# Meta-token columns of the normalised activations turned, scaled and split apart from the sequence tokens, with the start-up order of the engines rearranged

A Trainium2 kernel in raw Bass, reviewed for correctness before it was run.

## The reference

~~~python
import jax, jax.numpy as jnp
from jax import lax
import numpy as np
D_MODEL = 2048
BATCH = 1
SEQ = 256
DEPTH = 1
CHUNK = 64
N_META = 16
ATT_HEADS = 16
ATT_HEAD_DIM = 128
ATT_WIDTH = ATT_HEADS * ATT_HEAD_DIM
CONV_WIDTH = D_MODEL
CONV_GROUPS = 16
CONV_K = 3
Q_BLOCK = 128
EPS = 1e-6
_IN_SIZES = (ATT_WIDTH, ATT_WIDTH, ATT_WIDTH, ATT_HEADS, ATT_WIDTH,
             CONV_WIDTH, CONV_WIDTH, CONV_WIDTH, CONV_WIDTH, D_MODEL, D_MODEL)
N_IN = 4 * ATT_WIDTH + ATT_HEADS + 4 * CONV_WIDTH + 2 * D_MODEL
kernel_name = "fox_shortconv_gated_hybrid_block"
def _split_points():
    pts, acc = [], 0
    for s in _IN_SIZES[:-1]:
        acc += s
        pts.append(acc)
    return pts
def rmsnorm(x, g):
    xf = x.astype(jnp.float32)
    y = xf * lax.rsqrt(jnp.mean(xf * xf, axis=-1, keepdims=True) + EPS)
    return (y * g.astype(jnp.float32)).astype(x.dtype)
def forgetting_attention(q, k, v, log_f):
    b, l, h, dh = q.shape
    nb = l // Q_BLOCK
    c = jnp.cumsum(log_f, axis=1).transpose(0, 2, 1)
    scale = dh ** -0.5
    kpos = jnp.arange(l)
    q_blocks = q.reshape(b, nb, Q_BLOCK, h, dh).transpose(1, 0, 3, 2, 4)
    c_blocks = c.reshape(b, h, nb, Q_BLOCK).transpose(2, 0, 1, 3)
    starts = jnp.arange(nb) * Q_BLOCK
    def one_block(args):
        q_blk, c_blk, start = args
        s = jnp.einsum('bhqd,bkhd->bhqk', q_blk, k).astype(jnp.float32) * scale
        s = s + (c_blk[..., None] - c[:, :, None, :])
        qpos = start + jnp.arange(Q_BLOCK)
        causal = kpos[None, :] <= qpos[:, None]
        p = jax.nn.softmax(jnp.where(causal, s, -jnp.inf), axis=-1)
        return jnp.einsum('bhqk,bkhd->bqhd', p.astype(v.dtype), v)
    out = lax.map(one_block, (q_blocks, c_blocks, starts))
    return out.transpose(1, 0, 2, 3, 4).reshape(b, l, h * dh)
def short_conv(u, w):
    l = u.shape[1]
    up = jnp.pad(u, ((0, 0), (CONV_K - 1, 0), (0, 0)))
    out = up[:, 0:l] * w[0]
    for j in range(1, CONV_K):
        out = out + up[:, j:j + l] * w[j]
    return out
def hybrid_layer(x, norm_g, w_in, b_f, conv_w, w_att_o, w_conv_o, w_out):
    b, l, _ = x.shape
    h = rmsnorm(x, norm_g)
    proj = jnp.einsum('bld,dn->bln', h, w_in)
    (q, k, v, f_logit, z_att, u, gate_b, gate_c, z_conv,
     m_att, m_conv) = jnp.split(proj, _split_points(), axis=-1)
    heads = lambda t: t.reshape(b, l, ATT_HEADS, ATT_HEAD_DIM)
    log_f = jax.nn.log_sigmoid((f_logit + b_f).astype(jnp.float32))
    o_att = forgetting_attention(heads(q), heads(k), heads(v), log_f)
    y_att = jnp.einsum('blc,cd->bld', o_att * jax.nn.silu(z_att), w_att_o)
    o_conv = gate_b * short_conv(gate_c * u, conv_w)
    y_conv = jnp.einsum('blc,cd->bld', o_conv * jax.nn.silu(z_conv), w_conv_o)
    merged = jax.nn.sigmoid(m_att) * y_att + jax.nn.sigmoid(m_conv) * y_conv
    return x + jnp.einsum('bld,de->ble', merged, w_out)
def setup_inputs(seed: int = 0) -> dict:
    key = jax.random.key(seed)
    ks = jax.random.split(key, 11)
    f32 = jnp.float32
    x = jax.random.normal(ks[0], (BATCH, SEQ, D_MODEL), f32)
    meta_tokens = jax.random.normal(ks[1], (N_META, D_MODEL), f32)
    norm_gain = 1.0 + 0.01 * jax.random.normal(ks[2], (DEPTH, D_MODEL), f32)
    w_in = jax.random.normal(ks[3], (DEPTH, D_MODEL, N_IN), f32) * D_MODEL ** -0.5
    b_f = (jnp.linspace(1.0, 6.0, ATT_HEADS, dtype=f32)[None, :]
           + 0.1 * jax.random.normal(ks[4], (DEPTH, ATT_HEADS), f32))
    conv_w = jax.random.normal(ks[5], (DEPTH, CONV_K, CONV_WIDTH), f32) * CONV_K ** -0.5
    w_att_o = jax.random.normal(ks[6], (DEPTH, ATT_WIDTH, D_MODEL), f32) * ATT_WIDTH ** -0.5
    w_conv_o = jax.random.normal(ks[7], (DEPTH, CONV_WIDTH, D_MODEL), f32) * CONV_WIDTH ** -0.5
    w_out = jax.random.normal(ks[8], (DEPTH, D_MODEL, D_MODEL), f32) * D_MODEL ** -0.5
    final_gain = 1.0 + 0.01 * jax.random.normal(ks[9], (D_MODEL,), f32)
    return {"x": x, "meta_tokens": meta_tokens, "norm_gain": norm_gain, "w_in": w_in,
            "b_f": b_f, "conv_w": conv_w, "w_att_o": w_att_o, "w_conv_o": w_conv_o,
            "w_out": w_out, "final_gain": final_gain}
def reference(x, meta_tokens, norm_gain, w_in, b_f, conv_w, w_att_o, w_conv_o, w_out, final_gain):
    b = x.shape[0]
    l_real = N_META + x.shape[1]
    l_pad = -(-l_real // Q_BLOCK) * Q_BLOCK
    meta = jnp.broadcast_to(meta_tokens.astype(x.dtype)[None], (b, N_META, D_MODEL))
    hdn = jnp.concatenate([meta, x], axis=1)
    hdn = jnp.pad(hdn, ((0, 0), (0, l_pad - l_real), (0, 0)))
    for i in range(DEPTH):
        hdn = hybrid_layer(hdn, norm_gain[i], w_in[i], b_f[i], conv_w[i],
                           w_att_o[i], w_conv_o[i], w_out[i])
    hdn = rmsnorm(hdn, final_gain)
    return hdn[:, N_META:l_real]
_drawn_inputs = setup_inputs
def setup_inputs(seed=0):
    import zlib
    import numpy as np
    out = dict(_drawn_inputs(seed))
    spreads = {}
    factors = {}
    for name, (base, spread) in spreads.items():
        noise = np.random.default_rng([zlib.crc32(name.encode()), seed]).standard_normal(out[name].shape)
        drawn = base * np.exp(spread * noise) if base else spread * noise
        out[name] = __import__('jax').numpy.asarray(drawn.astype(out[name].dtype))
    for name, factor in factors.items():
        out[name] = (out[name] * factor).astype(out[name].dtype)
    return out
~~~

## The kernel before

This version passed the check below.

Parts that the change does not touch are left out, as marked.

~~~python
from contextlib import ExitStack
import concourse.bass as bass
from concourse import mybir
F32 = mybir.dt.float32
F32R = mybir.dt.float32r
ALU = mybir.AluOpType
ACT = mybir.ActivationFunctionType
AX = mybir.AxisListType
P = 128
D = 2048
SEQ = 256
META = 16
TOK = META + SEQ
HEADS = 16
DH = 128
TAPS = 3
EPS = 1e-6
SCALE = DH ** -0.5
NEG = -1e30
KT = D // P
PAIRS = KT // 2
CONV_TOK = SEQ + TAPS - 1
COL_Q, COL_K, COL_V, COL_F = 0, D, 2 * D, 3 * D
COL_Z = COL_F + HEADS
COL_U, COL_GB, COL_GC, COL_ZC = COL_Z + D, COL_Z + 2 * D, COL_Z + 3 * D, COL_Z + 4 * D
COL_MA, COL_MC = COL_Z + 5 * D, COL_Z + 6 * D
UNIT = 1024
RAW, RING, LEAD = 4, 8, 5
UK = 4
PER = KT // UK
N_CONV, N_F, N_MERGE, N_ATT, N_OUT = 4 * PER, 2, 2 * PER, 4 * PER, 2 * KT
U_CONV = 0
U_F = U_CONV + N_CONV * PAIRS
U_MC = U_F + N_F
U_ATT = U_MC + N_MERGE * PAIRS
U_MA = U_ATT + N_ATT * PAIRS
U_OUT = U_MA + N_MERGE * PAIRS
UNITS = U_OUT + N_OUT
OUT_STEP = 8
OUT_K = OUT_STEP // 2
HALF = 512
K0 = META + P
SC = K0 + TOK
TAIL = 2 * META
HI, LO = 0, 1
OUT_BANK = (4, 0)
A, B, C, E = 0, 2, 4, 6
FREE_A = {"conv": 1, "mc": 1 + PAIRS, "att": 1 + 2 * PAIRS, "ma": 1 + 4 * PAIRS, "out": 1 + 5 * PAIRS}
FREE_B = FREE_A
FREE_C = {"conv": 1, "f": 1 + PAIRS, "att": 2 + PAIRS, "out": 2 + 3 * PAIRS}
FREE_E = {"conv": 1, "att": 1 + PAIRS, "out": 1 + 3 * PAIRS}
def hybrid_block(nc, x, meta_tokens, norm_gain, w_in, b_f, conv_w, w_att_o, w_conv_o, w_out,
# ... lines 53 to 68 left out
    def place(reg, name, shape, dtype=F32):
# ... lines 70 to 74 left out
        assert at[reg] <= end[reg], name
        return t
    misc = lambda name, shape, dtype=F32: place("misc", name, shape, dtype)
    ident = misc("ident", [P, P])
    chan_rows = misc("chan_rows", [(TAPS + 1) * KT, P])
    chan = misc("chan", [P, TAPS + 1, KT])
    bf = misc("bf", [HEADS, 1])
    mask = misc("mask", [P, SC])
    gate = misc("gate", [P, 2, SEQ])
    prod = misc("prod", [P, 2, SEQ])
    prod2 = misc("prod2", [P, 2, SEQ])
    joined = misc("joined", [P, 2, SEQ])
    tail_row = misc("tail_row", [2 * META, 2])
    sumsq = misc("sumsq", [P, 2, 2])
    sums = misc("sums", [P, 2])
    warm_up = misc("warm_up", [P, 4])
    meta_sumsq = misc("meta_sumsq", [META, 1])
    y_sumsq = misc("y_sumsq", [P, 8])
    y_mean = misc("y_mean", [P, 8])
    var = misc("var", [P, 4])
    minus_half = misc("minus_half", [P, 4])
    rstd = misc("rstd", [P, 4])
    nmax = misc("nmax", [P, 2, 2])
    smax = misc("smax", [P, 2, 2])
    den = misc("den", [P, 2, 2])
    rden = misc("rden", [P, 2, 2])
    w_raw = place("raw", "w_raw", [P, RAW, UNIT])
    w_hi = place("hi", "w_hi", [P, RING, UNIT], F32R)
    w_lo = place("lo", "w_lo", [P, RING, UNIT], F32R)
    h_at, o_at, m_at = at["h"], at["o"], at["m"]
    x_nat = place("o", "x_nat", [P, 2, D])
    meta_nat = place("o", "meta_nat", [META, D])
    square = place("m", "square", [P, 2, D])
    p_at = at["p"]
    square_meta = place("p", "square_meta", [META, D])
    at["o"], at["m"], at["p"] = o_at, m_at, p_at
    h = place("h", "h", [P, 2, KT, TOK], F32R)
    o = place("o", "o", [P, 2, KT, SEQ], F32R)
    partial = place("p", "partial", [P, KT, SEQ])
    u_sb = place("m", "u_sb", [P, 2, CONV_TOK])
    cu = place("m", "cu", [P, 2, CONV_TOK])
    conv = [place("m", f"conv{j}", [P, 2, SEQ]) for j in range(TAPS)]
    conv_gated = place("m", "conv_gated", [P, 2, SEQ])
    at["m"] = m_at
    f_x = place("m", "f_x", [HEADS, TOK])
    f_na = place("m", "f_na", [HEADS, TOK])
    f_e = place("m", "f_e", [HEADS, TOK])
    f_l = place("m", "f_l", [HEADS, TOK])
    f_mn = place("m", "f_mn", [HEADS, TOK])
    f_nlog = place("m", "f_nlog", [HEADS, TOK])
    f_one = place("m", "f_one", [HEADS, TOK])
    neg_c = place("m", "neg_c", [HEADS, TOK])
    at["m"] = m_at
    neg_cb = place("m", "neg_cb", [P, 2, TOK])
    bias = place("m", "bias", [P, 2, SC])
    k_hi = place("m", "k_hi", [P, 2, TOK], F32R)
    k_lo = place("m", "k_lo", [P, 2, TOK], F32R)
    q_hi = place("m", "q_hi", [P, 2, SEQ], F32R)
    q_lo = place("m", "q_lo", [P, 2, SEQ], F32R)
    v_t = place("m", "v_t", [P, 2, 2 * P])
    v_hi = place("m", "v_hi", [P, 2, 2 * P], F32R)
    v_lo = place("m", "v_lo", [P, 2, 2 * P], F32R)
    probs = place("m", "probs", [P, 2, SC])
    probs_t = place("m", "probs_t", [P, 2, 2, 3 * P], F32R)
    v_tail_t = place("m", "v_tail_t", [P, 2, 2, META])
    probs_tail = place("m", "probs_tail", [P, 2, 2, META])
    v_tail = place("m", "v_tail", [3 * TAIL, 2, P], F32R)
    p_tail = place("m", "p_tail", [3 * TAIL, 2, 2, META], F32R)
    at["m"] = m_at
    m_hi = place("m", "m_hi", [P, KT, SEQ], F32R)
    m_lo = place("m", "m_lo", [P, KT, SEQ], F32R)
    at["h"], at["o"], at["p"] = h_at, o_at, p_at
    x_res = place("h", "x_res", [P, 2, D])
# ... lines 148 to 152 left out
    with ExitStack() as ctx:
        ps = ctx.enter_context(nc.psum_tensor("ps", [P, 8, 512], F32))
        sem = lambda name: ctx.enter_context(nc.semaphore(name))
        x_landed = [[sem(f"x_landed{t}{c}") for c in range(2)] for t in range(2)]
        meta_landed = sem("meta_landed")
        warm = sem("warm")
        rows_landed = sem("rows_landed")
        bf_landed = sem("bf_landed")
        w_landed = [sem(f"w_landed{s}") for s in range(RAW)]
        w_rounded = sem("w_rounded")
        w_split = sem("w_split")
        w_used = sem("w_used")
        w_first = sem("w_first")
        free = {A: sem("free_a"), B: sem("free_b"), C: sem("free_c"), E: sem("free_e")}
        consts = sem("consts")
        ones_made = sem("ones_made")
        ss_act, ss_dve = sem("ss_act"), sem("ss_dve")
        var_done, rstd_done = sem("var_done"), sem("rstd_done")
        normed = [sem(f"normed{t}") for t in range(3)]
        last_normed = sem("last_normed")
        chan_t, chan_done = sem("chan_t"), sem("chan_done")
        h_turned, h_rounded, h_split = sem("h_turned"), sem("h_rounded"), sem("h_split")
        conv_step, conv_sig = sem("conv_step"), sem("conv_sig")
        o_rounded, o_split = sem("o_rounded"), sem("o_split")
        f_dve, f_act, c_stored = sem("f_dve"), sem("f_act"), sem("c_stored")
        bias_landed, bias_made = sem("bias_landed"), sem("bias_made")
        q_split, gate_ready, mc_step = sem("q_split"), sem("gate_ready"), sem("mc_step")
        kq_rounded, v_rounded, p_rounded = sem("kq_rounded"), sem("v_rounded"), sem("p_rounded")
        s_done, exp_done, v_turned, p_turned, pv_done = (
            sem("s_done"), sem("exp_done"), sem("v_turned"), sem("p_turned"), sem("pv_done"))
        att_step, z_exp = sem("att_step"), sem("z_exp")
        merge_step, m_rounded, m_split = sem("merge_step"), sem("m_rounded"), sem("m_split")
        y_ready = sem("y_ready")
        x_res_landed, gain_landed = sem("x_res_landed"), sem("gain_landed")
        y_added, y_ss, y_gained, y_var, y_rstd = (
            sem("y_added"), sem("y_ss"), sem("y_gained"), sem("y_var"), sem("y_rstd"))
        y_scaled = [sem("y_scaled_left"), sem("y_scaled_right")]
        stored = sem("stored")
        block = ctx.enter_context(nc.Block())
        CONV_STEPS = 6
        ATT_STEPS = 9
        MERGE_STEPS = 2
        Y_PIECES = [(0, slice(0, UNIT)), (0, slice(UNIT, D)),
                    (1, slice(0, UNIT)), (1, slice(UNIT, UNIT + HALF)), (1, slice(UNIT + HALF, D))]
        Y_READY = (2, 4, 6, 7, 8)
        Y_LAST = (1, 4)
        def h_bank(k):
            return 2 + k % 6
        def count(i, per, c):
            return c if i is None else i * per + c
        @block.sync
        def _(sp):
            def load(i, per, c, src, k=UK):
                sp.wait_ge(w_split, count(i, per, c + 1))
                dst = w_raw[:, c % RAW, :].rearrange("p (k n) -> p k n", k=k)
                sp.dma_start(dst, src).then_inc(w_landed[c % RAW], 16)
            def load_stage(first, sources):
                per = PER * len(sources)
                with sp.Fori(1, PAIRS + 1) as i:
                    for j in range(per):
                        w_k, col = sources[j // PER]
                        rows = slice(j % PER * UK, j % PER * UK + UK)
                        load(i, per, first + j - per,
                             w_k[:, rows, bass.ds(i * (2 * P) + (col - 2 * P), 2 * P)])
            w_in_k, w_conv_k, w_att_k, w_out_k = (
                w.rearrange("(k p) n -> p k n", p=P) for w in (w_in, w_conv_o, w_att_o, w_out))
            for t in range(2):
                for c in range(2):
                    cols = slice(c * D // 2, (c + 1) * D // 2)
                    sp.dma_start(x_nat[:, t, cols], x[t * P:(t + 1) * P, cols]).then_inc(x_landed[t][c], 16)
            sp.dma_start(chan_rows[0:TAPS * KT, :], conv_w.rearrange("t (k p) -> (t k) p", p=P)
                         ).then_inc(rows_landed, 16)
            sp.dma_start(chan_rows[TAPS * KT:(TAPS + 1) * KT, :], norm_gain.rearrange("a (k p) -> (a k) p", p=P)
                         ).then_inc(rows_landed, 16)
            sp.dma_start(bf[:], b_f.rearrange("a h -> h a")).then_inc(bf_landed, 16)
# ... lines 228 to 233 left out
            with sp.Fori(0, N_OUT // OUT_STEP) as i:
                for j in range(OUT_STEP):
                    half = slice(j // OUT_K * UNIT, (j // OUT_K + 1) * UNIT)
                    load(i, OUT_STEP, U_OUT + j, w_out_k[:, bass.ds(i * OUT_K + j % OUT_K, 1), half], k=1)
            sp.wait_ge(w_used, RING + U_OUT)
# ... lines 239 to 248 left out
        def _(pool):
            nc.gpsimd.memset(ident[:], 1.0).then_inc(ones_made, 1)
            nc.gpsimd.memset(mask[:], 0.0).then_inc(ones_made, 1)
            nc.gpsimd.memset(minus_half[:], -0.5).then_inc(ones_made, 1)
# ... lines 253 to 260 left out
            nc.gpsimd.affine_select(out=mask[:, 0:K0], in_=mask[:, 0:K0], pattern=[[-1, K0]],
                                    compare_op=ALU.is_ge, fill=NEG, base=META, channel_multiplier=1)
            nc.gpsimd.affine_select(out=mask[:, K0:SC], in_=mask[:, K0:SC], pattern=[[-1, TOK]],
                                    compare_op=ALU.is_ge, fill=NEG, base=K0, channel_multiplier=1
                                    ).then_inc(consts, 1)
            for n, (t, rows) in enumerate(((0, P), (2, META), (1, P))):
                pool.wait_ge(var_done, n + 1)
                nc.gpsimd.tensor_tensor(rstd[0:rows, t:t + 1], var[0:rows, t:t + 1], minus_half[0:rows, t:t + 1],
                                        ALU.pow).then_inc(rstd_done, 1)
            pool.wait_ge(consts, 2)
            pool.sem_inc(bias_made, 1)
# ... lines 272 to 278 left out
            for t, n in enumerate(Y_LAST):
                pool.wait_ge(y_var, n + 1)
                nc.gpsimd.tensor_tensor(rstd[:, t:t + 1], y_mean[:, n:n + 1], minus_half[:, t:t + 1],
                                        ALU.pow).then_inc(y_rstd, 1)
        @block.scalar
        def _(act):
            def round_unit(i, per, c):
                act.wait_ge(w_landed[c % RAW], count(i, per // RAW * 16, c // RAW * 16 + 16))
                act.wait_ge(w_used, count(i, per, c + 1))
                nc.scalar.copy(w_hi[:, c % RING, :], w_raw[:, c % RAW, :]).then_inc(w_rounded, 1)
            act.dma_start(meta_nat[:], meta_tokens).then_inc(meta_landed, 16)
            act.wait_ge(ones_made, 3)
            nc.scalar.activation(warm_up[:], minus_half[:], ACT.Square).then_inc(warm, 1)
            for t in range(2):
                for c in range(2):
                    cols = slice(c * D // 2, (c + 1) * D // 2)
                    act.wait_ge(x_landed[t][c], 16)
                    nc.scalar.activation(square[:, t, cols], x_nat[:, t, cols], ACT.Square,
                                         accum_out=sumsq[:, t, c:c + 1]).then_inc(ss_act, 1)
            act.wait_ge(chan_t, 1)
            nc.scalar.copy(chan[:], ps[:, 0, 0:(TAPS + 1) * KT].rearrange("p (t k) -> p t k", k=KT)
                           ).then_inc(chan_done, 1)
            round_unit(None, 0, 0)
            act.wait_ge(rstd_done, 3)
            last_quarter = slice(3 * D // 4, D)
            nc.scalar.activation(x_nat[:, 1, last_quarter], x_nat[:, 1, last_quarter], ACT.Copy,
                                 scale=rstd[:, 1:2]).then_inc(last_normed, 1)
            act.wait_ge(chan_done, 1)
            for k in range(KT):
                act.wait_ge(h_turned, k + 1)
                nc.scalar.activation(h[:, HI, k, :], ps[:, h_bank(k), 0:TOK], ACT.Copy,
                                     scale=chan[:, TAPS, k:k + 1]).then_inc(h_rounded, 1)
                if k % 3 == 0 and k > 0:
                    round_unit(None, 0, k // 3)
            for n in range(KT // 3 + 1, LEAD + 1):
                round_unit(None, 0, n)
            with act.Fori(0, PAIRS) as i:
                for j in range(1, N_CONV + 1):
                    round_unit(i, N_CONV, U_CONV + j + LEAD)
                    if j == PER:
                        act.wait_ge(w_used, count(i, N_CONV, RING + U_CONV + j))
                        nc.scalar.copy(u_sb[:], ps[:, A:A + 2, 0:CONV_TOK]).then_inc(free[A], 1)
                act.wait_ge(free[E], count(i, 1, FREE_E["conv"] + 1))
                nc.scalar.activation(gate[:], joined[:], ACT.Sigmoid).then_inc(conv_sig, 1)
                act.wait_ge(conv_step, count(i, CONV_STEPS, 6))
                nc.scalar.copy(o[:, HI, bass.ds(i * 2, 2), :], prod2[:]).then_inc(o_rounded, 1)
            for j in range(1, N_F + 1):
                round_unit(None, 0, U_F + j + LEAD)
            act.wait_ge(f_dve, 1)
            nc.scalar.activation(f_e[:], f_na[:], ACT.Exp).then_inc(f_act, 1)
            act.wait_ge(f_act, 1)
# ... lines 330 to 339 left out
            with act.Fori(0, PAIRS) as i:
                for j in range(1, N_ATT + 1):
# ... lines 342 to 346 left out
                    if j in (PER, 2 * PER, 3 * PER):
# ... lines 348 to 351 left out
                        if j == PER:
                            nc.scalar.copy(k_hi[:], ps[:, A:A + 2, 0:TOK]).then_inc(kq_rounded, 1)
                        elif j == 2 * PER:
                            nc.scalar.copy(q_hi[:], joined[:]).then_inc(kq_rounded, 1)
                        else:
                            nc.scalar.copy(v_t[:], ps[:, A:A + 2, 0:2 * P])
                            nc.scalar.copy(v_tail_t[:], ps[:, A:A + 2, META:TOK].rearrange(
                                "p b (t n) -> p b t n", n=P)[:, :, :, P - META:P]).then_inc(free[A], 1)
                    if j == 11:
                        act.wait_ge(att_step, count(i, ATT_STEPS, 2))
# ... lines 362 to 382 left out
                act.wait_ge(free[B], count(i, 2, FREE_B["att"] + 2))
                nc.scalar.activation(gate[:], joined[:], ACT.Exp, scale=-1.0).then_inc(z_exp, 1)
                act.wait_ge(att_step, count(i, ATT_STEPS, ATT_STEPS))
                nc.scalar.copy(o[:, HI, bass.ds(i * 2, 2), :], prod2[:]).then_inc(o_rounded, 1)
            with act.Fori(0, PAIRS) as i:
                for j in range(1, N_MERGE + 1):
# ... lines 389 to 392 left out
                act.wait_ge(merge_step, count(i, MERGE_STEPS, 2))
                nc.scalar.copy(m_hi[:, bass.ds(i * 2, 2), :], prod2[:]).then_inc(m_rounded, 1)
            rest = UNITS - (U_OUT + 1 + LEAD)
            with act.Fori(0, rest // RING) as i:
# ... lines 397 to 400 left out
            for n, (t, cols) in enumerate(Y_PIECES):
# ... lines 402 to 404 left out
                if n in Y_LAST:
                    act.wait_ge(y_rstd, t + 1)
                    for cols in (slice(0, HALF), slice(HALF, UNIT)):
                        nc.scalar.activation(y[:, t, cols], y_gain[:, t, cols], ACT.Copy, scale=rstd[:, t:t + 1]
                                             ).then_inc(y_scaled[0], 1)
        @block.vector
        def _(dve):
            def split_unit(i, per, c):
                dve.wait_ge(w_rounded, count(i, per, c + 1))
                nc.vector.tensor_tensor(w_lo[:, c % RING, :], w_raw[:, c % RAW, :],
                                        w_hi[:, c % RING, :].bitcast(F32), ALU.subtract).then_inc(w_split, 1)
            def join(bank, dst):
                nc.vector.tensor_reduce(dst[:], ps[:, bank:bank + 2, :].rearrange("p b (s n) -> p b n s", n=SEQ),
                                        AX.X, ALU.add).then_inc(free[bank], 1)
            dve.sem_inc(w_split, RAW)
            dve.sem_inc(w_used, RING)
            dve.wait_ge(meta_landed, 16)
            nc.vector.tensor_tensor_reduce(out=square_meta[:], in0=meta_nat[:], in1=meta_nat[:], scale=1.0,
                                           scalar=0.0, op0=ALU.mult, op1=ALU.add,
                                           accum_out=meta_sumsq[:]).then_inc(ss_dve, 1)
            def mean_square(t):
                dve.wait_ge(ss_act, 2 * t + 2)
                nc.vector.tensor_tensor(sums[:, t:t + 1], sumsq[:, t, 0:1], sumsq[:, t, 1:2], ALU.add
                                        ).then_inc(ss_dve, 1)
                dve.wait_ge(ss_dve, t + 2)
                nc.vector.tensor_scalar(var[:, t:t + 1], sums[:, t:t + 1], 1.0 / D, EPS, ALU.mult,
                                        ALU.add).then_inc(var_done, 1)
            def normalise(t, c):
                cols = slice(c * D // 4, (c + 1) * D // 4)
                nc.vector.tensor_scalar(x_nat[:, t, cols], x_nat[:, t, cols], rstd[:, t:t + 1], None, ALU.mult
                                        ).then_inc(normed[t], 1)
            def normalise_meta(c):
                cols = slice(c * D // 2, (c + 1) * D // 2)
                nc.vector.tensor_scalar(meta_nat[:, cols], meta_nat[:, cols], rstd[0:META, 2:3], None, ALU.mult
                                        ).then_inc(normed[2], 1)
            mean_square(0)
            nc.vector.tensor_scalar(var[0:META, 2:3], meta_sumsq[:], 1.0 / D, EPS, ALU.mult,
                                    ALU.add).then_inc(var_done, 1)
            dve.wait_ge(rstd_done, 1)
            for c in range(4):
                normalise(0, c)
            dve.wait_ge(rstd_done, 2)
            normalise_meta(0)
            mean_square(1)
            normalise_meta(1)
            def split_first(k):
                dve.wait_ge(w_rounded, 1)
                w = slice(k * UNIT // UK, (k + 1) * UNIT // UK)
                nc.vector.tensor_tensor(w_lo[:, 0, w], w_raw[:, 0, w], w_hi[:, 0, w].bitcast(F32), ALU.subtract
                                        ).then_inc(w_split if k == UK - 1 else w_first, 1)
            def split_h(k):
                dve.wait_ge(h_rounded, k + 1)
                nc.vector.scalar_tensor_tensor(out=h[:, LO, k, :], in0=ps[:, h_bank(k), 0:TOK],
                                               scalar=chan[:, TAPS, k:k + 1], in1=h[:, HI, k, :].bitcast(F32),
                                               op0=ALU.mult, op1=ALU.subtract).then_inc(h_split, 1)
            dve.wait_ge(rstd_done, 3)
            normalise(1, 0)
            split_first(0)
            normalise(1, 1)
            normalise(1, 2)
            dve.wait_ge(chan_done, 1)
            split_h(0)
            for k in range(1, UK):
                split_first(k)
                split_h(k)
            for k in range(UK, KT):
                if k % 3 == 1:
                    split_unit(None, 0, k // 3)
                split_h(k)
            dve.wait_ge(h_split, KT)
            for bank in (A, B, C, E):
                dve.sem_inc(free[bank], 1)
            for n in range(KT // 3, LEAD + 1):
                split_unit(None, 0, n)
            with dve.Fori(0, PAIRS) as i:
                def step(n):
                    dve.wait_ge(conv_step, count(i, CONV_STEPS, n))
                for j in range(1, N_CONV + 1):
                    split_unit(i, N_CONV, U_CONV + j + LEAD)
                    if j == 2 * PER:
                        dve.wait_ge(w_used, count(i, N_CONV, RING + U_CONV + j))
                        dve.wait_ge(free[A], count(i, 1, FREE_A["conv"]))
                        nc.vector.tensor_tensor(cu[:], ps[:, B:B + 2, 0:CONV_TOK], u_sb[:], ALU.mult
                                                ).then_inc(free[B], 1)
                        dve.wait_ge(free[B], count(i, 1, FREE_B["conv"] + 1))
                        for tap in range(TAPS):
                            if tap > 0:
                                step(tap)
                            for b in range(2):
                                w = chan[:, tap, bass.ds(i * 2 + b, 1)]
                                shifted = cu[:, b, tap:tap + SEQ]
                                if tap == 0:
                                    last = nc.vector.tensor_scalar(conv[0][:, b, :], shifted, w, None, ALU.mult)
                                else:
                                    last = nc.vector.scalar_tensor_tensor(
                                        out=conv[tap][:, b, :], in0=shifted, scalar=w,
                                        in1=conv[tap - 1][:, b, :], op0=ALU.mult, op1=ALU.add)
                            last.then_inc(conv_step, 1)
                    if j == 3 * PER:
# ... lines 504 to 506 left out
                        step(3)
                        nc.vector.tensor_tensor(conv_gated[:], joined[:], conv[TAPS - 1][:], ALU.mult
                                                ).then_inc(conv_step, 1)
                dve.wait_ge(w_used, count(i, N_CONV, RING + U_CONV + N_CONV))
# ... lines 511 to 513 left out
                dve.wait_ge(conv_sig, count(i, 1, 1))
                nc.vector.tensor_tensor(prod[:], joined[:], gate[:], ALU.mult).then_inc(conv_step, 1)
                step(5)
                nc.vector.tensor_tensor(prod2[:], prod[:], conv_gated[:], ALU.mult).then_inc(conv_step, 1)
                dve.wait_ge(o_rounded, count(i, 1, 1))
                nc.vector.tensor_tensor(o[:, LO, bass.ds(i * 2, 2), :], prod2[:],
# ... lines 520 to 533 left out
            dve.wait_ge(f_act, 2)
            nc.vector.tensor_tensor(f_nlog[:], f_l[:], f_mn[:], ALU.subtract).then_inc(f_dve, 1)
            dve.wait_ge(f_dve, 3)
            nc.vector.tensor_tensor_scan(out=neg_c[:], data0=f_one[:], data1=f_nlog[:], initial=0.0,
                                         op0=ALU.mult, op1=ALU.add).then_inc(f_dve, 1)
            with dve.Fori(0, PAIRS) as i:
                for j in range(1, N_MERGE + 1):
# ... lines 541 to 550 left out
            with dve.Fori(0, PAIRS) as i:
                def step(n):
                    dve.wait_ge(att_step, count(i, ATT_STEPS, n))
                for j in range(1, N_ATT + 1):
# ... lines 555 to 572 left out
                    if j == 10:
# ... lines 574 to 582 left out
                        step(1)
                        nc.vector.tensor_scalar(nmax[:], smax[:], -1.0, None, ALU.mult).then_inc(att_step, 1)
                    if j == 12:
                        dve.wait_ge(exp_done, count(i, 1, 1))
# ... lines 587 to 617 left out
                dve.wait_ge(free[B], count(i, 2, FREE_B["att"] + 2))
                nc.vector.tensor_tensor(prod[:], joined[:], prod2[:], ALU.mult).then_inc(att_step, 1)
                dve.wait_ge(pv_done, count(i, 1, 1))
                step(8)
                join(E, joined)
                dve.wait_ge(free[E], count(i, 2, FREE_E["att"] + 2))
                nc.vector.tensor_tensor(prod2[:], joined[:], prod[:], ALU.mult).then_inc(att_step, 1)
                dve.wait_ge(o_rounded, count(i, 1, PAIRS + 1))
                nc.vector.tensor_tensor(o[:, LO, bass.ds(i * 2, 2), :], prod2[:],
# ... lines 627 to 629 left out
            with dve.Fori(0, PAIRS) as i:
# ... lines 631 to 638 left out
                dve.wait_ge(free[B], count(i, 1, FREE_B["ma"] + 1))
                nc.vector.tensor_tensor(prod[:], joined[:], gate[:], ALU.mult).then_inc(merge_step, 1)
                dve.wait_ge(merge_step, count(i, MERGE_STEPS, 1))
                nc.vector.tensor_tensor(prod2[:], prod[:], partial[:, bass.ds(i * 2, 2), :], ALU.add
# ... lines 643 to 655 left out
            for n, (t, cols) in enumerate(Y_PIECES):
# ... lines 657 to 674 left out
                if n in Y_LAST:
                    dve.wait_ge(y_gained, n + 1)
                    dve.wait_ge(y_rstd, t + 1)
                    for cols in (slice(UNIT, UNIT + HALF), slice(UNIT + HALF, D)):
                        nc.vector.tensor_scalar(y[:, t, cols], y_gain[:, t, cols], rstd[:, t:t + 1], None,
                                                ALU.mult).then_inc(y_scaled[1], 1)
        @block.tensor
        def _(pe):
            def project(i, per, c, bank, src, part, kt0, blocks=2, k_in=UK,
                        before=None, after=None, first=False):
                if not first:
# ... lines 686 to 688 left out
                for kk in range(k_in):
# ... lines 690 to 696 left out
                    for b in range(blocks):
                        w = slice(kk * width + b * P, kk * width + (b + 1) * P)
                        hi, lo = w_hi[:, c % RING, w], w_lo[:, c % RING, w]
                        if cols == SEQ:
                            last = wide_product(halves(bank + b), hi, lo, src[:, :, k, part],
                                                start=(k == 0), stop=(k == KT - 1))
                        else:
                            last = product(ps[:, bank + b, 0:cols], hi, lo, src[:, HI, k, part],
                                           src[:, LO, k, part], start=(k == 0), stop=(k == KT - 1))
                        if kk == k_in - 1 and b == blocks - 1:
                            last.then_inc(w_used, 1)
                    if after:
                        after(k)
            def product(dst, a_hi, a_lo, b_hi, b_lo, start=True, stop=True):
                nc.tensor.matmul(dst, a_hi, b_hi, start=start, stop=False)
                nc.tensor.matmul(dst, a_hi, b_lo, start=False, stop=False)
                return nc.tensor.matmul(dst, a_lo, b_hi, start=False, stop=stop)
            def halves(bank):
                return ps[:, bank, :].rearrange("p (s n) -> p s n", n=SEQ)
            def tails(ap):
                return ap.rearrange("p (t n) -> p t n", n=P)[:, :, P - META:P]
            def wide_product(dst, a_hi, a_lo, b, start=True, stop=True):
                nc.tensor.matmul(dst, a_hi, b, start=start, stop=False)
                return nc.tensor.matmul(dst[:, HI, :], a_lo, b[:, HI, :], start=False, stop=stop)
            ALL, REAL, CONV = slice(0, TOK), slice(META, TOK), slice(META - TAPS + 1, TOK)
            def keep_busy(n):
                for _ in range(n):
                    nc.tensor.transpose(ps[:, 1, 0:P], ident[:], ident[:])
            pe.wait_ge(consts, 1)
            pe.wait_ge(x_landed[0][1], 16)
            keep_busy(16)
            pe.wait_ge(rows_landed, 32)
            rows = (TAPS + 1) * KT
            nc.tensor.transpose(ps[:, 0, 0:rows], chan_rows[:], ident[0:rows, 0:rows]).then_inc(chan_t, 1)
            keep_busy(8)
            pe.wait_ge(chan_done, 1)
            AHEAD = 4
            def turn(k):
                if k >= 6:
                    pe.wait_ge(h_split, k - 5)
                ch = slice(k * P, (k + 1) * P)
                if k % 8 == 0:
                    pe.wait_ge(normed[2], k // 8 + 1)
                nc.tensor.transpose(ps[:, h_bank(k), 0:META], meta_nat[:, ch], ident[0:META, 0:META])
                for t in range(2):
                    if k == 12 and t == 1:
                        pe.wait_ge(last_normed, 1)
                    elif k % 4 == 0:
                        pe.wait_ge(normed[t], k // 4 + 1)
                    last = nc.tensor.transpose(ps[:, h_bank(k), META + t * P:META + (t + 1) * P],
                                               x_nat[:, t, ch], ident[:])
                last.then_inc(h_turned, 1)
            def conv_pair(i, first):
                for j in range(first, N_CONV):
                    bank = (A, B, C, E)[j // PER]
                    if j % PER == 0:
                        name = {A: FREE_A, B: FREE_B, C: FREE_C, E: FREE_E}[bank]
                        pe.wait_ge(free[bank], count(i, 1, name["conv"]))
                    part = CONV if j < 2 * PER else REAL
                    project(i, N_CONV, U_CONV + j, bank, h, part, j % PER * UK)
            for k in range(AHEAD):
                turn(k)
            for j in range(PER):
                def before(k):
                    pe.wait_ge(h_split, k + 1)
                def after(k):
                    if k + AHEAD < KT:
                        turn(k + AHEAD)
                project(None, 0, U_CONV + j, A, h, CONV, j * UK, before=before, after=after, first=(j == 0))
            conv_pair(None, PER)
            with pe.Fori(1, PAIRS) as i:
                conv_pair(i, 0)
            pe.wait_ge(free[C], FREE_C["f"])
            for j in range(N_F):
                project(None, 0, U_F + j, C, h, ALL, j * 8, blocks=1, k_in=8)
            with pe.Fori(0, PAIRS) as i:
                for j in range(N_MERGE):
                    bank = (A, B)[j // PER]
                    if j % PER == 0:
                        pe.wait_ge(free[bank], count(i, 1, FREE_A["mc"]))
                    if j == PER:
                        pe.wait_ge(o_split, PAIRS)
                    src, part = (h, REAL) if j < PER else (o, slice(0, SEQ))
                    project(i, N_MERGE, U_MC + j, bank, src, part, j % PER * UK)
            with pe.Fori(0, PAIRS) as i:
                for j in range(N_ATT):
# ... lines 783 to 785 left out
                    part = REAL if j // PER in (1, 3) else ALL
                    project(i, N_ATT, U_ATT + j, bank, h, part, j % PER * UK)
                    if j == 9:
                        pe.wait_ge(q_split, count(i, 1, 1))
                        pe.wait_ge(free[C], count(i, 2, FREE_C["att"]))
                        for b in range(2):
                            for qs, keys, dst in ((slice(0, P), slice(0, K0), slice(0, K0)),
                                                  (slice(P, 2 * P), slice(0, TOK), slice(K0, SC))):
                                last = product(ps[:, C + b, dst], q_hi[:, b, qs], q_lo[:, b, qs],
                                               k_hi[:, b, keys], k_lo[:, b, keys])
                        last.then_inc(s_done, 1)
                    if j == 12:
                        pe.wait_ge(free[A], count(i, 2, FREE_A["att"] + 2))
                        pe.wait_ge(free[E], count(i, 2, FREE_E["att"]))
                        for b in range(2):
                            for t in range(2):
                                toks = slice(t * P, (t + 1) * P)
                                nc.tensor.transpose(ps[:, E + b, toks], v_t[:, b, toks], ident[:])
                            last = nc.tensor.transpose(ps[0:TAIL, E + b, 2 * P:3 * P],
# ... lines 805 to 868 left out
_INS = ["x", "meta_tokens", "norm_gain", "w_in", "b_f", "conv_w", "w_att_o", "w_conv_o", "w_out", "final_gain"]
def kernel(**inputs):
# ... lines 871 to 875 left out
    for name in _INS:
# ... lines 877 to 880 left out
        args.append(nc.dram_tensor(f"in_{name}", a.shape, mybir.dt.from_np(a.dtype), kind="ExternalInput").ap())
    neg_c_dram = nc.dram_tensor("neg_c_dram", (HEADS, TOK), F32, kind="Internal").ap()
    out = nc.dram_tensor("out", (SEQ, D), F32, kind="ExternalOutput").ap()
# ... lines 884 to 887 left out
~~~

## The change

The start-up phase normalises, transposes, gain-scales and splits the activations into high and low float32r parts for the first projection. The change gives the sixteen meta tokens their own path. Their transposes go eight channel blocks at a time into one PSUM bank, and each half is scaled, rounded and split with one instruction per step instead of riding in every channel block. The sequence tokens then need two transposes per block over five rotating banks, and the normalising steps are interleaved so that TensorE can start on the first half of the tokens earlier.

~~~diff
--- before.py
+++ after.py
@@ -104,8 +104,9 @@
     h_at, o_at, m_at = at["h"], at["o"], at["m"]
     x_nat = place("o", "x_nat", [P, 2, D])
     meta_nat = place("o", "meta_nat", [META, D])
     square = place("m", "square", [P, 2, D])
+    meta_t = place("m", "meta_t", [P, KT, META])
     p_at = at["p"]
     square_meta = place("p", "square_meta", [META, D])
     at["o"], at["m"], at["p"] = o_at, m_at, p_at
     h = place("h", "h", [P, 2, KT, TOK], F32R)
@@ -170,8 +171,10 @@
         var_done, rstd_done = sem("var_done"), sem("rstd_done")
         normed = [sem(f"normed{t}") for t in range(3)]
         last_normed = sem("last_normed")
         chan_t, chan_done = sem("chan_t"), sem("chan_done")
+        meta_turned, meta_scaled = sem("meta_turned"), sem("meta_scaled")
+        meta_rounded, meta_split = sem("meta_rounded"), sem("meta_split")
         h_turned, h_rounded, h_split = sem("h_turned"), sem("h_rounded"), sem("h_split")
         conv_step, conv_sig = sem("conv_step"), sem("conv_sig")
         o_rounded, o_split = sem("o_rounded"), sem("o_split")
         f_dve, f_act, c_stored = sem("f_dve"), sem("f_act"), sem("c_stored")
@@ -195,10 +198,13 @@
         Y_PIECES = [(0, slice(0, UNIT)), (0, slice(UNIT, D)),
                     (1, slice(0, UNIT)), (1, slice(UNIT, UNIT + HALF)), (1, slice(UNIT + HALF, D))]
         Y_READY = (2, 4, 6, 7, 8)
         Y_LAST = (1, 4)
+        H_BANKS, META_BANK, HALF_KT = 5, 7, KT // 2
+        def half_kt(n):
+            return slice(n * HALF_KT, (n + 1) * HALF_KT)
         def h_bank(k):
-            return 2 + k % 6
+            return 2 + k % H_BANKS
         def count(i, per, c):
             return c if i is None else i * per + c
         @block.sync
         def _(sp):
@@ -298,17 +304,24 @@
             act.wait_ge(chan_t, 1)
             nc.scalar.copy(chan[:], ps[:, 0, 0:(TAPS + 1) * KT].rearrange("p (t k) -> p t k", k=KT)
                            ).then_inc(chan_done, 1)
             round_unit(None, 0, 0)
-            act.wait_ge(rstd_done, 3)
-            last_quarter = slice(3 * D // 4, D)
-            nc.scalar.activation(x_nat[:, 1, last_quarter], x_nat[:, 1, last_quarter], ACT.Copy,
-                                 scale=rstd[:, 1:2]).then_inc(last_normed, 1)
+            def round_meta(n):
+                act.wait_ge(meta_scaled, n + 1)
+                nc.scalar.copy(h[:, HI, half_kt(n), 0:META], meta_t[:, half_kt(n), :]).then_inc(meta_rounded, 1)
             act.wait_ge(chan_done, 1)
+            round_meta(0)
             for k in range(KT):
                 act.wait_ge(h_turned, k + 1)
-                nc.scalar.activation(h[:, HI, k, :], ps[:, h_bank(k), 0:TOK], ACT.Copy,
+                nc.scalar.activation(h[:, HI, k, META:TOK], ps[:, h_bank(k), 0:SEQ], ACT.Copy,
                                      scale=chan[:, TAPS, k:k + 1]).then_inc(h_rounded, 1)
+                if k == 1:
+                    act.wait_ge(rstd_done, 3)
+                    last_quarter = slice(3 * D // 4, D)
+                    nc.scalar.activation(x_nat[:, 1, last_quarter], x_nat[:, 1, last_quarter], ACT.Copy,
+                                         scale=rstd[:, 1:2]).then_inc(last_normed, 1)
+                if k == 4:
+                    round_meta(1)
                 if k % 3 == 0 and k > 0:
                     round_unit(None, 0, k // 3)
             for n in range(KT // 3 + 1, LEAD + 1):
                 round_unit(None, 0, n)
@@ -440,12 +453,12 @@
             mean_square(0)
             nc.vector.tensor_scalar(var[0:META, 2:3], meta_sumsq[:], 1.0 / D, EPS, ALU.mult,
                                     ALU.add).then_inc(var_done, 1)
             dve.wait_ge(rstd_done, 1)
-            for c in range(4):
-                normalise(0, c)
+            normalise(0, 0)
             dve.wait_ge(rstd_done, 2)
             normalise_meta(0)
+            normalise(0, 1)
             mean_square(1)
             normalise_meta(1)
             def split_first(k):
                 dve.wait_ge(w_rounded, 1)
@@ -453,26 +466,49 @@
                 nc.vector.tensor_tensor(w_lo[:, 0, w], w_raw[:, 0, w], w_hi[:, 0, w].bitcast(F32), ALU.subtract
                                         ).then_inc(w_split if k == UK - 1 else w_first, 1)
             def split_h(k):
                 dve.wait_ge(h_rounded, k + 1)
-                nc.vector.scalar_tensor_tensor(out=h[:, LO, k, :], in0=ps[:, h_bank(k), 0:TOK],
-                                               scalar=chan[:, TAPS, k:k + 1], in1=h[:, HI, k, :].bitcast(F32),
+                nc.vector.scalar_tensor_tensor(out=h[:, LO, k, META:TOK], in0=ps[:, h_bank(k), 0:SEQ],
+                                               scalar=chan[:, TAPS, k:k + 1],
+                                               in1=h[:, HI, k, META:TOK].bitcast(F32),
                                                op0=ALU.mult, op1=ALU.subtract).then_inc(h_split, 1)
+            def scale_meta(n):
+                dve.wait_ge(meta_turned, n + 1)
+                gains = chan[:, TAPS, half_kt(n)].unsqueeze(2).to_broadcast([P, HALF_KT, META])
+                nc.vector.tensor_tensor(meta_t[:, half_kt(n), :],
+                                        ps[:, META_BANK, n * P:(n + 1) * P].rearrange("p (k m) -> p k m", m=META),
+                                        gains, ALU.mult).then_inc(meta_scaled, 1)
+            def split_meta(n):
+                dve.wait_ge(meta_rounded, n + 1)
+                nc.vector.tensor_tensor(h[:, LO, half_kt(n), 0:META], meta_t[:, half_kt(n), :],
+                                        h[:, HI, half_kt(n), 0:META].bitcast(F32), ALU.subtract
+                                        ).then_inc(meta_split, 1)
             dve.wait_ge(rstd_done, 3)
             normalise(1, 0)
             split_first(0)
+            dve.wait_ge(chan_done, 1)
+            scale_meta(0)
             normalise(1, 1)
+            split_meta(0)
+            split_h(0)
+            split_first(1)
+            split_h(1)
+            normalise(0, 2)
+            split_first(2)
+            split_h(2)
             normalise(1, 2)
-            dve.wait_ge(chan_done, 1)
-            split_h(0)
-            for k in range(1, UK):
-                split_first(k)
-                split_h(k)
+            split_first(3)
+            split_h(3)
+            normalise(0, 3)
+            scale_meta(1)
             for k in range(UK, KT):
                 if k % 3 == 1:
                     split_unit(None, 0, k // 3)
                 split_h(k)
+                if k == UK:
+                    split_meta(1)
             dve.wait_ge(h_split, KT)
+            dve.wait_ge(meta_split, 2)
             for bank in (A, B, C, E):
                 dve.sem_inc(free[bank], 1)
             for n in range(KT // 3, LEAD + 1):
                 split_unit(None, 0, n)
@@ -731,22 +767,26 @@
             keep_busy(8)
             pe.wait_ge(chan_done, 1)
             AHEAD = 4
             def turn(k):
-                if k >= 6:
-                    pe.wait_ge(h_split, k - 5)
-                ch = slice(k * P, (k + 1) * P)
-                if k % 8 == 0:
-                    pe.wait_ge(normed[2], k // 8 + 1)
-                nc.tensor.transpose(ps[:, h_bank(k), 0:META], meta_nat[:, ch], ident[0:META, 0:META])
+                if k >= H_BANKS:
+                    pe.wait_ge(h_split, k - H_BANKS + 1)
                 for t in range(2):
-                    if k == 12 and t == 1:
-                        pe.wait_ge(last_normed, 1)
-                    elif k % 4 == 0:
-                        pe.wait_ge(normed[t], k // 4 + 1)
-                    last = nc.tensor.transpose(ps[:, h_bank(k), META + t * P:META + (t + 1) * P],
-                                               x_nat[:, t, ch], ident[:])
+                    last = turn_half(k, t)
                 last.then_inc(h_turned, 1)
+            def turn_half(k, t):
+                if k == 12 and t == 1:
+                    pe.wait_ge(last_normed, 1)
+                elif k % 4 == 0:
+                    pe.wait_ge(normed[t], k // 4 + 1)
+                return nc.tensor.transpose(ps[:, h_bank(k), t * P:(t + 1) * P], x_nat[:, t, k * P:(k + 1) * P],
+                                           ident[:])
+            def turn_meta(n):
+                pe.wait_ge(normed[2], n + 1)
+                for k in range(n * HALF_KT, (n + 1) * HALF_KT):
+                    last = nc.tensor.transpose(ps[:, META_BANK, k * META:(k + 1) * META],
+                                               meta_nat[:, k * P:(k + 1) * P], ident[0:META, 0:META])
+                last.then_inc(meta_turned, 1)
             def conv_pair(i, first):
                 for j in range(first, N_CONV):
                     bank = (A, B, C, E)[j // PER]
                     if j % PER == 0:
@@ -754,12 +794,17 @@
                         pe.wait_ge(free[bank], count(i, 1, name["conv"]))
                     part = CONV if j < 2 * PER else REAL
                     project(i, N_CONV, U_CONV + j, bank, h, part, j % PER * UK)
             for k in range(AHEAD):
-                turn(k)
+                turn_half(k, 0)
+            turn_meta(0)
+            for k in range(AHEAD):
+                turn_half(k, 1).then_inc(h_turned, 1)
+            turn_meta(1)
             for j in range(PER):
                 def before(k):
                     pe.wait_ge(h_split, k + 1)
+                    pe.wait_ge(meta_split, k // HALF_KT + 1)
                 def after(k):
                     if k + AHEAD < KT:
                         turn(k + AHEAD)
                 project(None, 0, U_CONV + j, A, h, CONV, j * UK, before=before, after=after, first=(j == 0))
~~~

## The check

The check is the build for the chip, then a run in the instruction-level simulator with its race detector on. The run must end, and the outputs must be finite and agree with the reference within bounds. The ways it can end:

A. it passes
B. a data race: two accesses to the same memory (SBUF, PSUM or DRAM) that nothing orders, a PSUM bank conflict among them
C. a semaphore race: a wait that different increments can meet, or an increment or clear that is not ordered with a wait and can change what the wait sees
D. deadlock or hang: instructions wait on each other for ever, whether the build finds the cycle, the simulator stops, or the run times out
E. NaN or inf turns up in an output or on the way
F. wrong values: finite, but they differ from the reference by more than the check allows
G. a read of memory that was never written or still holds another tile's data, or an access out of bounds
H. the build refuses the kernel: no space, an operand or instruction that the hardware rules do not allow, or a check of the builder such as low-precision accumulation
I. the chip stops the program with an error

## The review, before the run

**PSUM bank 7 (`META_BANK`).** TensorE writes columns 0–127 in `turn_meta(0)` and columns 128–255 in `turn_meta(1)`. VectorE reads each half in `scale_meta(n)` behind `dve.wait_ge(meta_turned, n + 1)`, so each half is written before it is read.

The other direction is open. After `turn_meta(0)`, TensorE issues four `turn_half(k, 1)` behind `normed[1] >= 1`, then `turn_meta(1)` behind `normed[2] >= 2`. VectorE reaches both values with `normalise_meta(1)` and `normalise(1, 0)`, which stand before `split_first(0)` and `scale_meta(0)`. TensorE never waits on `meta_scaled`, and its first `meta_split` wait comes after `turn_meta(1)`.

So eight transposes into bank 7 and the VectorE read of bank 7 are unordered. Bytes are disjoint (0–127 against 128–255), but both touch one bank on all 128 partitions. The Trainium skill's "PSUM — Partial Sum Buffer" page says TensorE writing while VectorE reads one bank and quadrant is an error even at disjoint columns.

The times are also close. Once `normalise(1, 0)` ends, TensorE has four 128-column transposes to do. VectorE has a 256-element subtract that may wait for `w_rounded`, then the 128-element read. The earlier kernel gave each rotating bank one owner at a time, so its pass says nothing for this pattern.

**Rotating banks.** `2 + k % 5` gives 2–6, clear of bank 7 and of A (0, 1). `turn(5)` reuses bank 2 after `h_split >= 1`, and in general the wait is `k - H_BANKS + 1`: correct. `turn(4)` takes bank 6 fresh. Each `turn_half(k, 1)` increments `h_turned` after both halves of its bank, in TensorE order.

**Release of E.** `free[E]` is raised only after `h_split` 16 and `meta_split` 2, so banks 6 and 7 are not reused early.

**Counts.**
- `normed[0]` reaches 4, waited at 1, 2, 3, 4 for k = 0, 4, 8, 12.
- `normed[1]` reaches 3, waited at 1, 2, 3; k = 12 uses `last_normed`.
- `meta_turned`, `meta_scaled`, `meta_rounded` and `meta_split` each reach 2, each from one engine.
- `var_done`, `rstd_done` and `ss_dve` keep their order.

**Deadlock.**
- ScalarE `round_meta(0)` needs `scale_meta(0)`, which needs `turn_meta(0)`.
- ScalarE at k = 4 needs `turn(4)`, which follows the first product and needs `h_split` 1 and `normed[1]` 2; `normalise(1, 1)` precedes `split_meta(0)`.
- `round_meta(1)` needs `scale_meta(1)`, placed after `split_h(3)`.
- `turn(8)` and `turn(12)` need normalisations issued before `split_h(4)`.
- No cycle found.

**SBUF.** `meta_t` takes 1 KiB after the 16 KiB `square` in region m. That region also holds `m_hi` and `m_lo`, 32 KiB together, so it fits. Convolution buffers end at 12,352 bytes, below it. Attention's `v_hi` overlaps it only much later, behind the projection chain. Late `normalise(0, 2)` and `normalise(0, 3)` write columns that TensorE reads only after the matching `normed[0]` wait. In-place ScalarE scaling of the last quarter follows `rstd_done` 3.

**Shapes and numerics.** Meta columns 0–15 and sequence columns 16–271 cover all of `h`, high and low. Gains broadcast over the meta tokens as [P, 8, 16]. `scale_meta` has one PSUM input. High is the rounded copy of `meta_t` and low is the remainder, as before. Several transposes in one bank are safe because none accumulates. The `before(k)` wait on `meta_split` covers k 0–7 and 8–15.

**Least trust:** `turn_meta(1)` beside `scale_meta(0)` on bank 7. It would pass only if the detector compares bytes alone, or looks only at overlap in time and the two happen to miss.

Chances: A 25, B 66, C 2, D 2, E 0, F 1, G 1, H 2, I 1.
Forecast: B.

## The result

The version failed with a data race.

~~~text
PsumBankConflict: PSUM bank conflict (core 0): DVE READ(ps) and the earlier PE WRITE(ps) both use PSUM bank 7, partitions 0-31, and nothing orders them: the earlier instruction is PE instruction #49 and engine DVE is only synchronized with PE instructions through #37. Two engines may not access one 2048-byte PSUM bank within the same 32-partition quadrant at the same time, reads included and whether or not their bytes overlap (here partitions 0-127 on PE and 0-127 on DVE): the bank is one single-ported RAM per partition and the hardware does not arbitrate. On trn2 the NEFF runs to completion and NRT reports TRAINIUM_NC_ERROR_TYPE_PSUM_COLLISION (NRT_EXEC_COMPLETED_WITH_ERR, code 1004), a colliding read can return corrupted data and a colliding Activation or DVE write is mostly dropped; measured for every pairing of a PE write, an Activation read or write and a DVE read or write in one block, clean across quadrants and across banks. Order the two with a semaphore wait, or put them on different banks. (neuron-cc's scheduler fences such pairs, in a pass concourse does not run; Tile serializes the accesses to each PSUM bank.)
Prior Instruction I-1999 :  PE Matmult out=[dt.float32@ps_set+3824:[[4096, 128], [1, 16]]] in=[dt.float32@ident_49_set:[[128, 16], [1, 16]], dt.float32@meta_nat_76_set+1920:[[2048, 16], [1, 128]]] start_tensor_calc=True stop_tensor_calc=True is_transpose=True tile_size=(32, 128) tile_position=(0, 0)  update:S[meta_turned]++1
Current Instruction I-1300 : DVE TensorTensor wait:S[meta_turned]>=1 out=[dt.float32@meta_t_78_set:[[256, 128], [1, 128]]] in=[dt.float32@ps_set+3584:[[4096, 128], [1, 128]], dt.float32@chan_51_set+48:[[64, 128], [1, 8], [0, 16]]] op=AluOpType.mult  update:S[meta_scaled]++1
~~~

## The repair

A later version passed the same check. Against the failing version:

~~~diff
--- before.py
+++ after.py
@@ -193,19 +193,19 @@
         stored = sem("stored")
         block = ctx.enter_context(nc.Block())
         CONV_STEPS = 6
         ATT_STEPS = 9
         MERGE_STEPS = 2
         Y_PIECES = [(0, slice(0, UNIT)), (0, slice(UNIT, D)),
                     (1, slice(0, UNIT)), (1, slice(UNIT, UNIT + HALF)), (1, slice(UNIT + HALF, D))]
         Y_READY = (2, 4, 6, 7, 8)
         Y_LAST = (1, 4)
-        H_BANKS, META_BANK, HALF_KT = 5, 7, KT // 2
+        H_BANKS, META_BANK, HALF_KT = 4, 6, KT // 2
         def half_kt(n):
             return slice(n * HALF_KT, (n + 1) * HALF_KT)
         def h_bank(k):
             return 2 + k % H_BANKS
         def count(i, per, c):
             return c if i is None else i * per + c
         @block.sync
         def _(sp):
             def load(i, per, c, src, k=UK):
@@ -469,19 +469,19 @@
                 dve.wait_ge(h_rounded, k + 1)
                 nc.vector.scalar_tensor_tensor(out=h[:, LO, k, META:TOK], in0=ps[:, h_bank(k), 0:SEQ],
                                                scalar=chan[:, TAPS, k:k + 1],
                                                in1=h[:, HI, k, META:TOK].bitcast(F32),
                                                op0=ALU.mult, op1=ALU.subtract).then_inc(h_split, 1)
             def scale_meta(n):
                 dve.wait_ge(meta_turned, n + 1)
                 gains = chan[:, TAPS, half_kt(n)].unsqueeze(2).to_broadcast([P, HALF_KT, META])
                 nc.vector.tensor_tensor(meta_t[:, half_kt(n), :],
-                                        ps[:, META_BANK, n * P:(n + 1) * P].rearrange("p (k m) -> p k m", m=META),
+                                        ps[:, META_BANK + n, 0:P].rearrange("p (k m) -> p k m", m=META),
                                         gains, ALU.mult).then_inc(meta_scaled, 1)
             def split_meta(n):
                 dve.wait_ge(meta_rounded, n + 1)
                 nc.vector.tensor_tensor(h[:, LO, half_kt(n), 0:META], meta_t[:, half_kt(n), :],
                                         h[:, HI, half_kt(n), 0:META].bitcast(F32), ALU.subtract
                                         ).then_inc(meta_split, 1)
             dve.wait_ge(rstd_done, 3)
             normalise(1, 0)
             split_first(0)
@@ -777,19 +777,19 @@
                 if k == 12 and t == 1:
                     pe.wait_ge(last_normed, 1)
                 elif k % 4 == 0:
                     pe.wait_ge(normed[t], k // 4 + 1)
                 return nc.tensor.transpose(ps[:, h_bank(k), t * P:(t + 1) * P], x_nat[:, t, k * P:(k + 1) * P],
                                            ident[:])
             def turn_meta(n):
                 pe.wait_ge(normed[2], n + 1)
                 for k in range(n * HALF_KT, (n + 1) * HALF_KT):
-                    last = nc.tensor.transpose(ps[:, META_BANK, k * META:(k + 1) * META],
+                    last = nc.tensor.transpose(ps[:, META_BANK + n, k % HALF_KT * META:(k % HALF_KT + 1) * META],
                                                meta_nat[:, k * P:(k + 1) * P], ident[0:META, 0:META])
                 last.then_inc(meta_turned, 1)
             def conv_pair(i, first):
                 for j in range(first, N_CONV):
                     bank = (A, B, C, E)[j // PER]
                     if j % PER == 0:
                         name = {A: FREE_A, B: FREE_B, C: FREE_C, E: FREE_E}[bank]
                         pe.wait_ge(free[bank], count(i, 1, name["conv"]))
                     part = CONV if j < 2 * PER else REAL
~~~

## Which parts matter

Each of these was run through the same check:

- only the part of the repair at lines 202 to 202 (from `H_BANKS, META_BANK, HALF_KT = 5, 7, KT // 2`) of the failing version: failed with a data race, as before
- only the part of the repair at lines 478 to 478 (from `ps[:, META_BANK, n * P:(n + 1) * P].rearrange("p (k m) -> p k m", m=ME`) of the failing version: was refused by the build ("IndexError: index 8 for dimension 1 is out of range [0, 8) for [128, 8, 512]. Note bass does not support negative indexing. /   line 929, in kernel: hybrid_block(nc, *args, neg_c_dram, out) /   line 423, in hybrid_block: @block.vector")
- only the part of the repair at lines 786 to 786 (from `last = nc.tensor.transpose(ps[:, META_BANK, k * META:(k + 1) * META],`) of the failing version: was refused by the build ("IndexError: index 8 for dimension 1 is out of range [0, 8) for [128, 8, 512]. Note bass does not support negative indexing. /   line 929, in kernel: hybrid_block(nc, *args, neg_c_dram, out) /   line 717, in hybrid_block: @block.tensor")
- the repair without its part at lines 202 to 202 (from `H_BANKS, META_BANK, HALF_KT = 5, 7, KT // 2`) of the failing version: was refused by the build ("IndexError: index 8 for dimension 1 is out of range [0, 8) for [128, 8, 512]. Note bass does not support negative indexing. /   line 929, in kernel: hybrid_block(nc, *args, neg_c_dram, out) /   line 423, in hybrid_block: @block.vector")
- the repair without its part at lines 478 to 478 (from `ps[:, META_BANK, n * P:(n + 1) * P].rearrange("p (k m) -> p k m", m=ME`) of the failing version: read memory that it had not written, or went out of bounds ("RuntimeError: Attempt to read data for psum tensor ps (id: 1) accessed memory that's uninitialized")
- the repair without its part at lines 786 to 786 (from `last = nc.tensor.transpose(ps[:, META_BANK, k * META:(k + 1) * META],`) of the failing version: failed with a data race, as before

## Why

**The fault.** Both halves of the meta tokens share PSUM bank 7, and nothing orders the writes of the second half against the read of the first. `turn_meta(n)` writes `ps[:, META_BANK, k * META:(k + 1) * META]`, so half 0 fills columns 0–127 and half 1 fills columns 128–255. `scale_meta(n)` reads `ps[:, META_BANK, n * P:(n + 1) * P]` after `dve.wait_ge(meta_turned, n + 1)`.

That wait covers the half being read. Nothing keeps TensorE out of the bank while the read runs. Between the transposes of `turn_meta(0)` and those of `turn_meta(1)`, TensorE waits only on `normed[1]` at 1 and `normed[2]` at 2. VectorE raises both before it reaches `scale_meta(0)`. TensorE never waits on `meta_scaled`, and its first wait on `meta_split` comes in `before`, after `turn_meta(1)`.

**The message, counted out.** TensorE issues these instructions:
- 16 in `keep_busy(16)`, the `chan_rows` transpose, and 8 in `keep_busy(8)`: 25 in all.
- Four `turn_half(k, 0)`: 26–29.
- `turn_meta(0)`: 30–37.
- Four `turn_half(k, 1)`: 38–41.
- `turn_meta(1)`: 42–49.

`meta_turned` reaches 1 at instruction 37, which is the tool's "only synchronized with PE instructions through #37". The named write, #49, goes to `ps_set+3824`. That is 7 × 512 + 240, so column 240 and k = 15, the last transpose of `turn_meta(1)`. The read starts at `ps_set+3584` (bank 7, column 0) and uses `chan` from offset 48, which is `TAPS * KT`. It is `scale_meta(0)`. The bytes are disjoint, but the bank and all 128 partitions are shared.

**The repair.** Three lines act together:
- `H_BANKS, META_BANK, HALF_KT = 4, 6, KT // 2` shrinks the rotation to banks 2–5 and leaves 6 and 7 for the meta halves.
- The write moves to `META_BANK + n`, with columns taken modulo `HALF_KT`.
- The read moves to `META_BANK + n`, columns 0–127.

`turn_meta(1)` now writes bank 7 while `scale_meta(0)` reads bank 6. The two remain unordered, but they no longer share a bank. This is a cure: it removes the conflict and does not hide it from the checker.

**What the part runs decide.** No line of the repair is idle.
- The constants alone still race, because both halves then share bank 6.
- Without the constants, `META_BANK + 1` is 8, and the build refuses the index.
- Without the write change, TensorE still puts both halves into bank 6, and the race stays.
- Without the read change, the second half is sought in bank 6 at columns 128–255, which nothing wrote, and the run stops on an uninitialised read.

The rotation survives the loss of a bank because the wait `h_split, k - H_BANKS + 1` follows the constant. `H_BANKS` is now 4, so the bank wait in `turn(4)` asks only that block 0 be split.

**A smaller alternative, not run.** `pe.wait_ge(meta_scaled, 1)` before `turn_meta(1)` would order the pair in one bank. By reading, `scale_meta(0)` needs nothing from `turn_meta(1)`, so no cycle is seen. TensorE might then stall there.

**Not settled.** The checker objects to missing order. The report does not show whether the two accesses would overlap in time, nor which of the eight writes would collide.

## On a chip

It could do harm on a chip: the skill page on PSUM reports that a TensorE write and a VectorE read overlapping in one bank and quadrant, even at disjoint columns, raise the collision error (status 1004) and mostly return wrong data to the reader. Here that reader would be `scale_meta(0)`, which fills the first half of `meta_t`, the source of the first eight channel blocks of the meta tokens. Whether the two meet in time on silicon is shown by nothing above.

## The review in hindsight

The review was right, and named the very pair in the report. The deciding step was to follow the reverse direction of the hand-off: "TensorE never waits on `meta_scaled`, and its first `meta_split` wait comes after `turn_meta(1)`." It then judged the conflict by bank and partitions and not by bytes, which made the disjoint columns 0–127 and 128–255 no defence.

It left 25 for a pass, on the chance that the detector compares bytes alone or looks only at overlap in time. The tool's text closes both: it objects "whether or not their bytes overlap" and reports that "nothing orders them". The review's timing estimate was therefore not needed for the forecast. Its clearance of the release of E and the semaphore counts agrees with the repair, which left those waits and increments as they were and passed. The five-bank rotation it cleared appears in no passing run, since the repair rotates over four banks.

## What to carry to other kernels

When a change packs several hand-offs between TensorE and a reader into one PSUM bank, check both directions: the reader's wait for its data, and the writer's wait before it next touches that bank, even at other columns. Count order by bank and 32-partition quadrant, since disjoint bytes give no protection. If the next write should run ahead of the read, give it another bank, and move the writer's index, the reader's index and the bank budget together; the partial repairs above raced, read unwritten PSUM or did not build.
